# A change to a kernel

A Trainium2 kernel in raw Bass. Each change is traced through the code before it is run; then its result is given, and at the end why.

## The inputs

From the reference program:

~~~python
D_MODEL = 2048
BATCH = 1
SEQ = 256
DEPTH = 1
DEC_BATCH = 8
DEC_SEQ = 8
PAST_LEN = 1024
PAGE_SIZE = 128
N_HEADS = 16
HEAD_DIM = 64
KV_HEADS = 4
NSA_WIDTH = N_HEADS * HEAD_DIM
KV_WIDTH = KV_HEADS * HEAD_DIM
ROT_DIM = HEAD_DIM // 4
ROPE_THETA = 500000.0
L_CMP = 32
STRIDE = 16
CMP_R = L_CMP // STRIDE
CMP_HIDDEN = 128
L_SEL = 64
SEL_RATIO = L_SEL // STRIDE
SEL_INNER = (L_SEL - L_CMP) // STRIDE + 1
TOP_N = 16
WINDOW = 512
WIN_QB = 128
SEL_QB = 32
SGU_WIDTH = D_MODEL // 2
SGU_GROUPS = 8
SGU_GROUP_DIM = SGU_WIDTH // SGU_GROUPS
CHUNK = 128
MIX_WIDTH = NSA_WIDTH + SGU_WIDTH
IN_COLS = NSA_WIDTH + 6 * KV_WIDTH + 3 * N_HEADS + 2 * SGU_WIDTH
N_MEM = 256
MEM_HEADS = 4
MEM_HEAD_DIM = 128
MEM_WIDTH = MEM_HEADS * MEM_HEAD_DIM
N_GROUPS = 4
EXPERTS_PER_GROUP = 4
N_EXPERTS = N_GROUPS * EXPERTS_PER_GROUP
TOP_K_IN_GROUP = 2
EXPERT_FF = 512
EPS = 1e-6
NEG_INF = -1e30
BIG = 1e9
kernel_name = 'nsa_gmlp_hybrid_step'
~~~

The reference program's inputs, by name, type and shape:

~~~text
x_prompt: float32 [1, 256, 2048]
x_sample: float32 [8, 8, 2048]
cache_cmp_k: float32 [1, 80, 128, 4, 64]
cache_cmp_v: float32 [1, 80, 128, 4, 64]
cache_sel_k: float32 [1, 80, 128, 4, 64]
cache_sel_v: float32 [1, 80, 128, 4, 64]
cache_win_k: float32 [1, 8, 512, 4, 64]
cache_win_v: float32 [1, 8, 512, 4, 64]
cache_mem_k: float32 [1, 8, 256, 4, 128]
cache_mem_v: float32 [1, 8, 256, 4, 128]
page_table: int32 [8, 8]
mem_prompt: float32 [1, 256, 2048]
w_in: float32 [1, 2048, 4656]
g_attn_norm: float32 [1, 2048]
pe_cmp_k: float32 [1, 32, 64]
w_cmp_k1: float32 [1, 2048, 128]
w_cmp_k2: float32 [1, 128, 64]
pe_cmp_v: float32 [1, 32, 64]
w_cmp_v1: float32 [1, 2048, 128]
w_cmp_v2: float32 [1, 128, 64]
g_sgu_v: float32 [1, 1024]
w_sgu: float32 [1, 8, 128, 128]
b_sgu: float32 [1, 8, 128]
g_nsa_out: float32 [1, 1024]
g_sgu_out: float32 [1, 1024]
w_out: float32 [1, 2048, 2048]
g_mem_norm: float32 [1, 2048]
g_mem_src: float32 [1, 2048]
w_mem_q: float32 [1, 2048, 512]
w_mem_k: float32 [1, 2048, 512]
w_mem_v: float32 [1, 2048, 512]
w_mem_o: float32 [1, 512, 2048]
g_moe_norm: float32 [1, 2048]
w_router_group: float32 [1, 2048, 4]
w_router_expert: float32 [1, 2048, 16]
w_exp_gate: float32 [1, 16, 2048, 512]
w_exp_up: float32 [1, 16, 2048, 512]
w_exp_down: float32 [1, 16, 512, 2048]
g_final: float32 [2048]
~~~

## The kernel

This version passes the check below. Parts that the changes do not touch are left out, as marked.

~~~python
from contextlib import ExitStack, contextmanager
import concourse.bass as bass
import numpy as np
from concourse import mybir
F32 = mybir.dt.float32
I32 = mybir.dt.int32
ALU = mybir.AluOpType
ACT = mybir.ActivationFunctionType
AX = mybir.AxisListType.X
D = 2048
P = 128
KC = D // P
# ... lines 13 to 92 left out
        "before": np.tile((np.arange(NE)[None, :] < np.arange(NE)[:, None]).reshape(1, -1) * 1.0, (P, 1)),
# ... lines 94 to 111 left out
        self.sem, self.n, self.turn, self.eng = sem, 0, 0, None
# ... lines 113 to 121 left out
        start, self.turn = self.n, i * per
        yield
        assert self.n - start == per, self.n - start
        self.n, self.turn = start + turns * per, 0
def trunk(nc, A, out, scratch, const_at):
    top = ExitStack()
    with top:
# ... lines 129 to 160 left out
        w_view = lambda name: A[name][0].rearrange("(p c) n -> p c n", c=KC)
# ... lines 162 to 167 left out
        def gather_cmp(pool, turn):
            u, i = turn % 2, turn // 2
            pool.indirect_dma_start(out=raw[:, u, :], out_offset=None,
                                    in_=A[("cache_cmp_k", "cache_cmp_v")[u]][0].rearrange("p (n s) g d -> (p n) (s g d)", s=STRIDE),
# ... lines 172 to 190 left out
        with ExitStack() as scope:
            mem_x = sb(scope, "mem_x", [P, 2, D])
            x0 = sb(scope, "x0", [P, TILES, D])
            hn = sb(scope, "hn", [P, 3, D])
# ... lines 195 to 209 left out
            with nc.Block() as block:
                @block.sync
                def _(sp):
                    sp.dma_start(mem_x[:, 0, :], A["mem_prompt"][0, 0:P]).then_inc(mem_loaded[0], 16)
                    sp.dma_start(const[:, 0:P], A["const"][:, 0:P]).then_inc(first_loaded, 16)
                    sp.dma_start(gain_src[:, :], A["g_mem_src"][0].rearrange("(p c) -> p c", c=KC)).then_inc(first_loaded, 16)
                    sp.dma_start(mem_x[:, 1, :], A["mem_prompt"][0, P:2 * P]).then_inc(mem_loaded[1], 16)
                    for q in range(4):
                        sp.dma_start(wbuf[0][:, 4 * q:4 * q + 4, :], w_view("w_mem_k")[:, 4 * q:4 * q + 4, :]).then_inc(wk_loaded[q], 16)
                    for r in range(2):
                        sp.dma_start(x0[:, r, :], A["x_prompt"][0, r * P:(r + 1) * P, :]).then_inc(x_loaded[r], 16)
                    sp.dma_start(x0[0:NS, 2, :], A["x_sample"].rearrange("b t n -> (b t) n")).then_inc(x_loaded[2], 16)
                    sp.dma_start(gain_attn[:, :], A["g_attn_norm"][0].rearrange("(p c) -> p c", c=KC)).then_inc(gain_loaded, 16)
                    sp.dma_start(wbuf[1][:, :, :], w_view("w_mem_v")).then_inc(wv_loaded, 16)
                    sp.dma_start(const[:, GAP_END:], A["const"][:, GAP_END:]).then_inc(const_loaded, 16)
                    for dst, src in ((gain_mem, "g_mem_norm"), (gain_moe, "g_moe_norm")):
                        sp.dma_start(dst[:, :], A[src][0].rearrange("(p c) -> p c", c=KC)).then_inc(const_loaded, 16)
                    sp.dma_start(gain_mix[0:64, :], A["g_nsa_out"][0].rearrange("(p c) -> p c", c=KC)).then_inc(const_loaded, 16)
                    sp.dma_start(gain_mix[64:128, :], A["g_sgu_out"][0].rearrange("(p c) -> p c", c=KC)).then_inc(const_loaded, 16)
                    sp.dma_start(pages_T[:, :], A["page_table"].rearrange("(i u) n -> (u n) i", u=2), allow_slow_non_contiguous=True).then_inc(pages_in, 16)
# ... lines 230 to 246 left out
                def _(dve):
                    own = dve_steps.on(dve)
                    def normalise(k):
# ... lines 250 to 252 left out
                        dve.tensor_scalar(v, v, 1.0 / D, EPS, ALU.mult, ALU.add).then_inc(scaled, 1)
# ... lines 254 to 277 left out
                def _(pe):
                    def turn(k):
# ... lines 280 to 283 left out
                        for j in range(4):
                            for y in range(4):
                                mm = pe.transpose(bank[T_BANKS[k][j]][:, y * P:y * P + rows], of[:, 4 * j + y:D:KC], ident[0:rows, 0:rows])
# ... lines 287 to 315 left out
        with ExitStack() as scope:
# ... lines 317 to 369 left out
            with nc.Block() as block:
                @block.sync
                def _(sp):
# ... lines 373 to 397 left out
                    sp.dma_start(vgain[:, :], A["g_sgu_v"][0].partition_broadcast(P)).then_inc(vgain_loaded, 16)
                    for r in range(2):
                        store(out["mem_v_p"][0, 0, r * P:(r + 1) * P].rearrange("r h d -> r (h d)"), mem_kv[:, r, MW:2 * MW])
                    for n in range(1, NT_IN):
# ... lines 402 to 419 left out
                        if n == V1:
                            for u, kind in enumerate("kv"):
                                sp.dma_start(w1[:, u, :, :], A[f"w_cmp_{kind}1"][0].rearrange("(m p) h -> p m h", p=P)).then_inc(cw_loaded, 16)
                                sp.dma_start(pe_rows[0:KC, u, :], A[f"pe_cmp_{kind}"][0].rearrange("(m l) d -> m (l d)", m=KC)).then_inc(cw_loaded, 16)
                            for h in range(2):
                                sp.dma_start(w2k[:, HD * h:HD * h + HD], A["w_cmp_k2"][0]).then_inc(cw_loaded, 16)
                            sp.dma_start(w2v[:, :], A["w_cmp_v2"][0]).then_inc(cw_loaded, 16)
# ... lines 427 to 516 left out
                def _(act):
                    own = act_steps.on(act)
                    act.wait_ge(blank_q, 2)
                    def copy_windows(b):
                        for cache, dst in (("cache_win_k", "win_k_s"), ("cache_win_v", "win_v_s")):
                            act.dma_start(out[dst][0, b, 0:WIN - NT].rearrange("(s t) g d -> s (t g d)", s=NT),
                                          A[cache][0, b, NT:WIN].rearrange("(s t) g d -> s (t g d)", s=NT)).then_inc(window_out, 16)
# ... lines 524 to 694 left out
        def ids_of(sp, b):
            return [sp.value_load(pages[0:1, b * NPG + j:b * NPG + j + 1], min_val=0, max_val=A["cache_sel_k"].shape[1] - 1)
                    for j in range(NPG)]
        with ExitStack() as scope:
# ... lines 699 to 720 left out
            with nc.Block() as block:
                @block.sync
                def _(sp):
                    sp.dma_start(const[:, P:GAP_END], A["const"][:, P:GAP_END]).then_inc(pages_loaded, 16)
                    sp.dma_start(pages[:, :], A["page_table"].rearrange("b n -> (b n)").unsqueeze(0)).then_inc(pages_loaded, 16)
# ... lines 726 to 916 left out
        with ExitStack() as scope:
# ... lines 918 to 951 left out
            with nc.Block() as block:
                @block.sync
                def _(sp):
                    def load_keys(b, ids):
                        for m in range(3):
                            if b:
                                sp.wait_ge(k_turned[1], (b - 1) * 3 + m + 1)
                            for j in range(4 * m, min(4 * m + 4, NPG)):
                                sp.dma_start(k_in[:, j, :], A["cache_sel_k"][0, bass.ds(ids[j], 1)].rearrange("o p g d -> (o p) (g d)")).then_inc(k_loaded[m], 16)
                        sp.dma_start(k_in[:, NPG:12, :], A["cache_win_k"][0, b].rearrange("(n p) g d -> p n (g d)", p=P)).then_inc(k_loaded[2], 16)
                    def load_values(b, ids):
# ... lines 963 to 965 left out
                        for j in range(NPG):
                            sp.dma_start(to[:, j, :], A["cache_sel_v"][0, bass.ds(ids[j], 1)].rearrange("o p g d -> (o p) (g d)")).then_inc(done, 16)
                        sp.dma_start(to[:, NPG:12, :], A["cache_win_v"][0, b].rearrange("(n p) g d -> p n (g d)", p=P)).then_inc(done, 16)
# ... lines 969 to 1183 left out
        mix = mix_scope.enter_context(nc.sbuf_tensor("mix", [P, TILES, D], F32, side="right"))
        with ExitStack() as scope:
# ... lines 1186 to 1219 left out
            with nc.Block() as block:
                @block.sync
                def _(sp):
                    sp.dma_start(w_s, A["w_sgu"][0].rearrange("g t s -> t g s")).then_inc(ws_loaded, 16)
                    sp.dma_start(b_s[:, :], A["b_sgu"][0]).then_inc(ws_loaded, 16)
# ... lines 1225 to 1501 left out
        x = sb(top, "x", [P, TILES, D])
# ... lines 1503 to 1510 left out
        ring = nc.alloc_sbuf_tensor_at("ring", [P, 5, KC * 512], F32, offset=ring_at)
# ... lines 1512 to 1518 left out
        w_d = W[:, 1, :].rearrange("p (c n) -> p c n", n=D)
# ... lines 1520 to 1522 left out
        def gate_loads(e):
            g = A["w_exp_gate"][0, bass.ds(e, 1)].rearrange("o (p c) f -> (o p) c f", c=KC)
            w_g = ring[:, bass.ds(gate_unit(e), 1), :].rearrange("p o (c n) -> p (o c) n", n=FF)
            return [(w_g[:, quarter(q), :], g[:, quarter(q), :]) for q in range(4)]
        def up_loads(e):
            up = A["w_exp_up"][0, bass.ds(e, 1)].rearrange("o (p c) f -> (o p) c f", c=KC)
            return [(w_u[:, quarter(q), :], up[:, quarter(q), :]) for q in range(4)]
        def down_loads(e):
            d = A["w_exp_down"][0, bass.ds(e, 1)].rearrange("o (p c) n -> (o p) c n", c=4)
            return [(w_d[:, q, :], d[:, q, :]) for q in range(4)]
        with ExitStack() as scope:
# ... lines 1534 to 1541 left out
            w_o = W[:, 0, :].rearrange("p (c n) -> p c n", n=D)
            m_keyT = W[:, 1, :].rearrange("p (h b k) -> p h b k", h=MH, b=NB)
            hn_moe = W[:, 1, 0:TILES * D].rearrange("p (r n) -> p r n", n=D)
            o_rows = W[:, 1, TILES * D:TILES * D + 2 * MW].rearrange("p (m n) -> p m n", m=2)
            junk_moe = W[:, 1, TILES * D + 2 * MW:TILES * D + 3 * MW]
# ... lines 1547 to 1555 left out
            tiled = lambda name, b: A[name][0, b].rearrange("(k p) h d -> p k (h d)", p=P)
# ... lines 1557 to 1576 left out
            with nc.Block() as block:
                @block.sync
                def _(sp):
# ... lines 1580 to 1582 left out
                    sp.dma_start(x[:, 0:2, :], A["x_prompt"][0].rearrange("(r p) n -> p r n", p=P)).then_inc(x_again, 16)
                    sp.dma_start(x[0:NS, 2, :], A["x_sample"].rearrange("b t n -> (b t) n")).then_inc(x_again, 16)
# ... lines 1585 to 1593 left out
                    for a in range(0, 2 * TILES * P, P):
                        sp.dma_start(scratch["moe_y"][a:a + P].rearrange("p (n c) -> p n c", c=256),
                                     blank_rows[:, :].unsqueeze(1).to_broadcast([P, D // 256, 256])).then_inc(blank_stored, 16)
# ... lines 1597 to 1602 left out
                    for n in range(4):
                        sp.dma_start(w_o[:, :, 512 * n:512 * n + 512],
                                     A["w_mem_o"][0].rearrange("(c p) n -> p c n", p=P)[:, :, 512 * n:512 * n + 512]).then_inc(wo_loaded[n], 16)
# ... lines 1606 to 1626 left out
                def _(pe):
                    def turn(kind, r):
                        if kind != MIX or r:
                            pe.wait_ge(normed, TILES * kind + r)
                        for j in range(4):
# ... lines 1632 to 1634 left out
                            for c in range(4):
                                mm = pe.transpose(bank[T_BANKS[kind][j % 2]][:, c * P:c * P + ROWS[r]],
                                                  hn_of(kind, r)[:, 4 * j + c:D:KC], ident[0:ROWS[r], 0:ROWS[r]])
# ... lines 1638 to 1846 left out
                def _(dve):
# ... lines 1848 to 1862 left out
                    def stats(v, r):
# ... lines 1864 to 1866 left out
                        dve.tensor_scalar(ms[0:rows, v, r:r + 1], ms[0:rows, v, r:r + 1], 1.0 / D, EPS, ALU.mult, ALU.add).then_inc(scaled, 1)
# ... lines 1868 to 2056 left out
                    L(dve.tensor_tensor(both[:, :, :], sel[:, :, 0, :], sel[:, :, 1, :], ALU.add))
                    dve.tensor_tensor(both[:, :, :], both[:, :, :], wide(cst("valid"), NE), ALU.mult).then_inc(sel_ready, 1)
                    dve.wait_ge(g_exp, 1)
                    L(dve.reduce_sum(m[:, 1, :], eg[:, :, :], AX))
                    dve.wait_ge(e_exp, 1)
                    L(dve.tensor_scalar(m[:, 6, :], m[:, 5, :], 1.0, None, ALU.add))
                    L(dve.tensor_tensor(m[:, 6, :], m[:, 6, :], m[:, 1, :], ALU.mult))
                    L(dve.reciprocal(wts[:, :, 0], m[:, 6, :]))
                    L(dve.tensor_tensor(wts[:, :, 1], wts[:, :, 0], m[:, 5, :], ALU.mult))
                    dve.wait_ge(totals_made, 1)
                    selj = sel[:, :, :, :].rearrange("p r k e -> p (r k) e")
                    L(dve.tensor_tensor(over[:, :, :], bank[0][:, 0:NE].unsqueeze(2).to_broadcast([P, NE, 5]),
                                        cst("tile_over").unsqueeze(1).to_broadcast([P, NE, 5]), ALU.is_gt))
                    L(dve.reduce_sum(tiles[:, :], over[:, :, :], AX))
                    L(dve.tensor_tensor(prior[:, :, :], cst("before", to="p (e f) -> p e f", e=NE),
                                        tiles[:, :].unsqueeze(1).to_broadcast([P, NE, NE]), ALU.mult))
                    L(dve.reduce_sum(start_at[:, :], prior[:, :, :], AX))
                    dve.wait_ge(rank_made, 1)
                    for r in range(TILES):
                        ins = dve.tensor_tensor(pick[:, 0, 2 * r:2 * r + 2, :], bank[1][:, NE * r:NE * r + NE].unsqueeze(1).to_broadcast([P, 2, NE]),
                                                sel[:, r, :, :], ALU.mult)
                    dve.tensor_tensor(pick[:, 1], start_at[:, :].unsqueeze(1).to_broadcast([P, PAIRS, NE]), selj, ALU.mult)
                    dve.tensor_tensor(total[:, 0:1], start_at[0:1, NE - 1:NE], tiles[0:1, NE - 1:NE], ALU.add)
                    L(dve.tensor_tensor(owner[:, :, :], start_at[0:1, :].unsqueeze(1).to_broadcast([1, TURNS_MAX + 2, NE]),
                                        cst("turn_no")[0:1, :].unsqueeze(2).to_broadcast([1, TURNS_MAX + 2, NE]), ALU.is_le))
                    dve.reduce_sum(rank[:, 0:2, :], pick[:, :, :, :], AX)
                    dve.reduce_sum(owner_f[:, :], owner[:, :, :], AX)
                    L(dve.tensor_scalar(halves[:, :], cst("pair_no")[0:1, :], total[:, 0:1], None, ALU.is_lt))
                    dve.reduce_sum(total[:, 1:2], halves[:, :], AX)
                    dve.tensor_scalar(experts[:, :], owner_f[:, :], -1.0, None, ALU.add)
                    dve.tensor_scalar(ahead[:, :], owner_f[:, :], 1.0, float(NE - 1), ALU.add, ALU.min)
                    L(dve.tensor_tensor(past[:, :, :], rank[:, 0, :].unsqueeze(2).to_broadcast([P, PAIRS, 4]),
                                        cst("tile_over")[:, 1:5].unsqueeze(1).to_broadcast([P, PAIRS, 4]), ALU.is_ge))
                    dve.tensor_copy(pairs[:, 0:1], total[:, 1:2])
                    dve.tensor_scalar(pairs[:, 1:2], total[:, 1:2], -1.0, None, ALU.add)
                    L(dve.reduce_sum(rank[:, 2, :], past[:, :, :], AX))
                    L(dve.tensor_tensor(rank[:, 1, :], rank[:, 1, :], rank[:, 2, :], ALU.add))
                    dve.scalar_tensor_tensor(out=rank[:, 0, :], in0=rank[:, 2, :], scalar=-float(NS), in1=rank[:, 0, :], op0=ALU.mult, op1=ALU.add)
                    L(dve.tensor_tensor(turn_hot[:, :, :], rank[:, 1, :].unsqueeze(2).to_broadcast([P, PAIRS, TURNS_MAX + 2]),
                                        cst("turn_no").unsqueeze(1).to_broadcast([P, PAIRS, TURNS_MAX + 2]), ALU.is_equal))
                    dve.tensor_tensor(slot_hot[:, :, :], rank[:, 0, :].unsqueeze(2).to_broadcast([P, PAIRS, P]),
                                      cst("slot_no").unsqueeze(1).to_broadcast([P, PAIRS, P]), ALU.is_equal)
                    for v, value in enumerate((cst("token1"), cst("place1"), wts[:, :, :].rearrange("p r k -> p (r k)"))):
                        ins = dve.tensor_tensor(planes[:, :, v, :], turn_hot[:, :, :], value.unsqueeze(2).to_broadcast([P, PAIRS, TURNS_MAX + 2]), ALU.mult)
                    ins.then_inc(planes_ready, 1)
                    dve.wait_ge(table_made, 1)
                    table = bank[2][:, 0:3 * (TURNS_MAX + 2)].rearrange("p (v t) -> p v t", v=3)
                    dve.tensor_scalar(token_at[:, :], table[:, 0, :], -1.0, 0.0, ALU.add, ALU.max)
                    L(dve.tensor_scalar(blank[:, :], table[:, 1, :], 0.5, float(BLANK), ALU.is_lt, ALU.mult))
                    dve.tensor_copy(rows_at[:, 0:2, 0], token_at[:, 0:2])
                    dve.tensor_tensor(rows_at[:, 2:, 0], token_at[:, 2:], blank[:, 2:], ALU.add)
                    for h in range(2):
                        dve.scalar_tensor_tensor(out=rows_at[:, :, 1 + h], in0=table[:, 1, :], scalar=cst("lane")[:, h:h + 1], in1=blank[:, :],
                                                 op0=ALU.add, op1=ALU.add)
                    L(dve.tensor_copy(row_w[:, :], table[:, 2, :]))
        mixT_scope.close()
        with ExitStack() as scope:
            side = lambda name, shape, dt=F32: scope.enter_context(nc.sbuf_tensor(name, shape, dt, side="right"))
            hT = side("hT_e", [P, 2, KC, NS])
            gate = side("gate", [P, FF])
            from_row = side("from_row", [P, 2], I32)
            to_row = side("to_row", [P, 2, 2], I32)
            token = side("token", [P, 6])
            own_rows = side("own_rows", [P, 5, NS])
            to_ready = sem("e_to_ready")
            UP = slice(NS, P)
            rows_in = x[UP, 2, :]
            y = const[:, P:P + 2048].rearrange("p (u h n) -> p u h n", u=2, h=2)
            actT = const[:, P + 2048:P + 2048 + 4 * NS].rearrange("p (k r) -> p k r", k=4)
            pe_passed, slot_ready, h_turned, h_copied, silu_ready, act_ready, a_turned, a_copied, y_copied_a, y_copied_d, y_stored = (
                sem("e_" + n) for n in ("pe_passed", "slot_ready", "h_turned", "h_copied", "silu_ready", "act_ready", "a_turned", "a_copied",
                                        "y_copied_a", "y_copied_d", "y_stored"))
            gathered = sem("e_gathered")
            token_ready, token_split, own_ready, own_moved, pre_added, summed = (sem("e_" + n) for n in (
                "token_ready", "token_split", "own_ready", "own_moved", "pre_added", "summed"))
            junk = w_d[:, 0, :]
            ms = side("f_ms", [P, TILES])
            squared, scaled, rooted, ready, stored = (sem("f_" + n) for n in ("squared", "scaled", "rooted", "ready", "stored"))
            ORDER = [0, 1, 2]
            MOVED = {0: 2, 1: 0, 2: 2}
# ... lines 2137 to 2143 stand in the diff
                last = last_pair(eng)
                with eng.Fori(0, last) as i:
                    for u in range(2):
                        body(i * 2 + u, u, i)
                body(last * 2, 0, last)
                final(last * 2 + 1)
            with nc.Block() as block:
                @block.sync
                def _(sp):
                    expert_of = lambda turn: sp.value_load(experts[0:1, bass.ds(turn, 1)], min_val=0, max_val=NE - 1)
                    ahead_of = lambda turn: sp.value_load(ahead[0:1, bass.ds(turn, 1)], min_val=2, max_val=NE - 1)
                    n = sp.value_load(pairs[0:1, 0:1], min_val=NE // 2, max_val=TURNS_MAX // 2)
                    def load_up(turn, e, previous):
                        for q, (dst, src) in enumerate(up_loads(e)):
                            sp.wait_ge(gu_used[q], turn)
                            sp.dma_start(dst, src, cond=(e > previous)).then_inc(u_loaded[q], 16)
                    def load_down(turn, e, previous):
                        for q, (dst, src) in enumerate(down_loads(e)):
                            sp.wait_ge(d_used[q], turn)
                            sp.dma_start(dst, src, cond=(e > previous)).then_inc(d_loaded[q], 16)
                    def load_gate_ahead(turn):
                        following, before = ahead_of(turn), ahead_of(turn - 1)
                        for q, (dst, src) in enumerate(gate_loads(following)):
                            sp.wait_ge(g_loaded[q], turn * 16 + 32)
                            sp.dma_start(dst, src, cond=(following > before)).then_inc(g_loaded[q], 16)
# ... lines 2169 to 2177 stand in the diff
                    last = last_pair(sp)
                    for q in range(4):
                        sp.wait_ge(gu_used[q], last * 2 + 1)
                        sp.wait_ge(g_loaded[q], n * 32 + 32)
                    sp.wait_ge(y_stored, last * 64 + 32)
                    for r in ORDER:
                        rows = P if r < 2 else NS
# ... lines 2185 to 2191 stand in the diff
                        sp.dma_start(dst, x[0:(P if r < 2 else NS), r, :]).then_inc(stored, 16)
                    sp.wait_ge(stored, 16 * TILES)
                    sp.wait_ge(window_out, 32 * NB)
                @block.gpsimd
                def _(pool):
                    def gather(turn, u):
                        pool.tensor_copy(from_row[:, u:u + 1], rows_at[:, bass.ds(turn, 1), 0]).then_inc(slot_ready, 1)
                        pool.wait_ge(slot_ready, turn + 1)
                        pool.sem_inc(pool_passed, 1)
                        pool.indirect_dma_start(out=rows_in, out_offset=None, in_=scratch["hn"],
                                                in_offset=bass.IndirectOffsetOnAxis(ap=from_row[0:NS, u:u + 1], axis=0),
                                                bounds_check=SEQ + NS - 1, oob_is_err=False).then_inc(gathered, 16)
                    gather(0, 0)
                    y_rows = scratch["moe_y"].rearrange("r (n c) -> (r n) c", c=512)
                    def step(turn, u, i):
                        pool.wait_ge(h_turned, turn * 2 + 2)
                        gather(turn + 1, 1 - u)
                        pool.wait_ge(y_stored, turn * 32)
                        pool.tensor_copy(to_row[:, u, :], rows_at[:, bass.ds(turn, 1), 1:3].rearrange("p o c -> p (o c)")).then_inc(to_ready, 1)
                        pool.wait_ge(to_ready, turn + 1)
                        pool.wait_ge(y_copied_a, turn + 1)
                        pool.wait_ge(y_copied_d, turn + 1)
                        pool.sem_inc(pool_passed, 1)
                        for h in range(2):
                            pool.indirect_dma_start(out=y_rows, out_offset=bass.IndirectOffsetOnAxis(ap=to_row[:, u, h:h + 1], axis=0),
                                                    in_=y[:, u, h, :], in_offset=None, bounds_check=8 * TILES * P - 1, oob_is_err=False).then_inc(y_stored, 16)
                    def final(turn):
                        pool.tensor_copy(token[:, 0:1], rows_at[:, bass.ds(turn, 1), 0]).then_inc(token_ready, 1)
                        pool.wait_ge(h_turned, turn * 2 + 2)
                        gather(turn + 1, 0)
                    turns(pool, step, final)
                    pool.wait_ge(gathered, 16)
                @block.tensor
                def _(pe):
                    def turn_rows(turn):
                        pe.wait_ge(gathered, turn * 16 + 16)
                        pe.sem_inc(pe_passed, 1)
                        for h in range(2):
                            for k in range(8):
                                mm = pe.transpose(bank[6 + h][:, k * NS:k * NS + NS], rows_in[:, 8 * h + k:D:KC], ident[UP, UP])
                            mm.then_inc(h_turned, 1)
                    def gate_up(turn, u, e):
                        w_g = ring[:, bass.ds(gate_unit(e), 1), :].rearrange("p o (c n) -> p (o c) n", n=FF)
                        pe.wait_ge(h_copied, turn * 2 + 2)
                        for q in range(4):
                            pe.wait_ge(g_loaded[q], turn * 16 + 16)
                            pe.wait_ge(u_loaded[q], turn * 16 + 16)
                            pe.sem_inc(pe_passed, 1)
                            for c in range(4 * q, 4 * q + 4):
                                pe.matmul(bank[4 + u][0:NS, :], hT[:, u, c, :], w_g[:, c, :], start=(c == 0), stop=(c == KC - 1))
                                mm = pe.matmul(bank[4 + u][UP, :], hT[:, u, c, :], w_u[:, c, :], start=(c == 0), stop=(c == KC - 1))
                            mm.then_inc(gu_used[q], 1)
                    def down(turn, u):
                        pe.wait_ge(act_ready, turn + 1)
                        pe.sem_inc(pe_passed, 1)
                        for k in range(4):
                            mm = pe.transpose(bank[5 - u][:, k * NS:k * NS + NS], gate[UP, k:FF:4], ident[UP, UP])
                        mm.then_inc(a_turned, 1)
                        pe.wait_ge(a_copied, turn + 1)
                        pe.wait_ge(y_copied_a, turn)
                        pe.wait_ge(y_copied_d, turn)
                        for q in range(4):
                            pe.wait_ge(d_loaded[q], turn * 16 + 16)
                            for n in range(4):
                                lane = slice(NS * (n % 2), NS * (n % 2) + NS)
                                mm = pe.matmul(bank[2 * u + n // 2][lane, :], actT[:, q, :], w_d[:, q, 512 * n:512 * n + 512], start=(q == 0), stop=(q == 3))
                            mm.then_inc(d_used[q], 1)
                    expert_of = lambda turn: pe.value_load(experts[0:1, bass.ds(turn, 1)], min_val=0, max_val=NE - 1)
                    last = pe.value_load(pairs[0:1, 1:2], min_val=NE // 2 - 1, max_val=TURNS_MAX // 2 - 1)
                    def between(turn, u):
                        turn_rows(turn + 1)
                        e = expert_of(turn + 1)
                        down(turn, u)
                        gate_up(turn + 1, 1 - u, e)
                    turn_rows(0)
                    gate_up(0, 0, expert_of(0))
                    with pe.Fori(0, last) as i:
                        for u in range(2):
                            between(i * 2 + u, u)
                    between(last * 2, 0)
# ... lines 2272 to 2312 left out
                def _(dve):
# ... lines 2314 to 2330 left out
                    def final(turn):
# ... lines 2332 to 2338 left out
                        for k, r in enumerate(ORDER):
                            rows = P if r < 2 else NS
                            dve.wait_ge(y_loaded[r], 32)
                            dve.tensor_tensor(x[0:rows, r, :], x[0:rows, r, :], y2[0][0:rows, r, :], ALU.add).then_inc(pre_added, 1)
                            dve.wait_ge(pre_added, 2 * k + 1)
                            dve.tensor_tensor(x[0:rows, r, :], x[0:rows, r, :], y2[1][0:rows, r, :], ALU.add).then_inc(pre_added, 1)
# ... lines 2345 to 2353 left out
                    def finish(k):
# ... lines 2355 to 2357 left out
                        dve.tensor_scalar(ms[rows, r:r + 1], ms[rows, r:r + 1], 1.0 / D, EPS, ALU.mult, ALU.add).then_inc(scaled, 1)
                        dve.wait_ge(rooted, k + 1)
                        own.link(dve.reciprocal(ms[rows, r:r + 1], ms[rows, r:r + 1]))
                        if k == 0:
                            dve.wait_ge(gf_loaded, 16)
                        dve.scalar_tensor_tensor(out=x[rows, r, :], in0=x[rows, r, :], scalar=ms[rows, r:r + 1], in1=gf[rows],
# ... lines 2364 to 2371 left out
_OUTS = [("y_p", (1, SEQ, D)), ("y_s", (NB, NT, D))] \
# ... lines 2373 to 2376 left out
_SCRATCH = {"gates": (NS, 48), "hn": (SEQ + NS, D), "slots": ((3 * NE + 1) * P, 4), "moe_y": (2 * TILES * P, D)}
# ... lines 2378 to 2394 left out
~~~

## The check

Each version is built for the chip and then run in the instruction-level simulator with its race detector on. The run must end, and the outputs must be finite and agree with the reference within bounds. A version can fail by a data race, a semaphore race, a deadlock, NaN or inf, wrong values, a read of memory that it has not written, or a refusal by the build. The simulator fills memory that was never written with NaN and refuses most reads of bytes that still belong to an earlier tile.

## Change 1, to the kernel above

~~~diff
--- before.py
+++ after.py
@@ -2137,7 +2137,7 @@
             gf_loaded = sem("f_gf_loaded")
             y_loaded = [sem(f"f_y_loaded{r}") for r in range(TILES)]
             y2 = [ring[:, unit, :].rearrange("p (r n) -> p r n", n=D) for unit in (gate_unit(NE - 3), gate_unit(NE - 2))]
-            gf = y2[0][:, 3, :]
+            gf = side("gf", [P, D])
             def last_pair(eng):
                 return eng.value_load(pairs[0:1, 1:2], min_val=NE // 2 - 1, max_val=TURNS_MAX // 2 - 1)
             def turns(eng, body, final):
@@ -2169,9 +2169,10 @@
                     def loads(turn):
                         e, previous = expert_of(turn), expert_of(turn - 1)
                         load_up(turn, e, previous)
+                        load_down(turn, e, previous)
                         load_gate_ahead(turn)
-                        load_down(turn, e, previous)
                     loads(1)
+                    sp.dma_start(gf[:, :], A["g_final"].partition_broadcast(P)).then_inc(gf_loaded, 16)
                     with sp.Fori(1, n) as i:
                         for u in range(2):
                             loads(i * 2 + u)
@@ -2185,7 +2186,6 @@
                         for k in range(2):
                             a = (k * TILES + r) * P
                             sp.dma_start(y2[k][0:rows, r, :], scratch["moe_y"][a:a + rows]).then_inc(y_loaded[r], 16)
-                    sp.dma_start(gf, A["g_final"].partition_broadcast(P)).then_inc(gf_loaded, 16)
                     for k, r in enumerate(ORDER):
                         sp.wait_ge(ready, k + 1)
                         dst = out["y_p"][0, r * P:(r + 1) * P] if r < 2 else out["y_s"].rearrange("b t n -> (b t) n")
~~~

### Trace

1. The hunks, in order.
 - `gf` stops being the AP `y2[0][:, 3, :]`, a spare quarter of one ring unit, and becomes a new right-side tensor `[P, D]` F32.
 - In `loads`, `load_down` moves ahead of `load_gate_ahead`. This touches `d_used`, `d_loaded` and `g_loaded`.
 - The `g_final` load into `gf` (`gf_loaded`, +16) is issued after `loads(1)`.
 - The old `g_final` load after the `y2` loads goes.

2. Does the swap close a cycle of waits? SP now runs `loads(1)` as up, down, gate ahead.
 - `load_up(1)` waits `gu_used[q]` >= 1, which `gate_up(0)` gives.
 - `load_down(1)` waits `d_used[q]` >= 1, from `down(0)`. PE's order is `turn_rows(1)`, `down(0)`, `gate_up(1)`. `down(0)` needs `d_loaded` >= 16, which an earlier load gives.
 - `gate_up(1)` needs `u_loaded` >= 32, issued before SP blocks, and `g_loaded` >= 32.
 - `load_gate_ahead(1)` waits `g_loaded[q]` >= 48, so three gate loads are already under way. Its increment makes 64, first needed on PE by `gate_up(3)`.

3. A middle trip, turn 5: up waits `gu_used` >= 5, down waits `d_used` >= 5 (`down(4)`), and the gate load raises `g_loaded` to 128, wanted by `gate_up(7)`. `down(4)` precedes `gate_up(5)` on PE and needs `d_loaded` >= 80, raised by `loads(4)`. On the last trips SP waits for work that PE does before anything depending on the later gate load. No cycle is formed.

4. Can the later gate load overwrite a live unit? `ahead` is expert + 2, capped at NE - 1, and the load follows `load_up`'s waits on all four `gu_used[q]`, as before. The swap only delays it, so the ordering of that write is no weaker.

5. Who writes `gf` before its read? The new DMA covers all 128 partitions and 2048 columns and raises `gf_loaded` to 16. DVE's `dve.wait_ge(gf_loaded, 16)` stands before the `scalar_tensor_tensor` with `in1=gf[rows]`. One DMA owns the semaphore. The former home needed the ring to be finished; the new bytes do not depend on the ring. The early issue is therefore ordered by its own wait.

6. Is there room for the new tensor? It takes 2048 * 4 = 8192 bytes per partition. The live tensors with printed shapes, in bytes per partition (NS = 8 * 8 = 64, TILES = 3):
 - `ring` [P, 5, 16*512]: 5 * 8192 * 4 = 163840.
 - `x` [P, 3, 2048]: 24576. Sum 188416.
 - `const`, at least through `actT`'s end, 128 + 2048 + 256 = 2432 columns: 9728. Sum 198144.
 - `hT` [P, 2, 16, 64]: 8192. Sum 206336.
 - `gate` [P, 512]: 2048. Sum 208384.
 - `own_rows` [P, 5, 64]: 1280. Sum 209664.
 - `from_row` 8, `to_row` 16, `token` 24, `ms` 12 (this one also right side): 60. Sum 209724.

7. The Trainium skill's SBUF page gives 224 KiB active per partition and about 208 KiB usable after 16 KiB of descriptor scratch, that is 212992 bytes. Before the change the printed floor leaves about 3 KiB. The unlisted remainder (`rows_at`, `row_w`, the `const` tail with `before`'s 256 columns and `slot_no`'s 128, and others) comes on top. Those two tables alone take 1536 bytes if they lie past the gap, which still agrees with a passing kernel.

8. After the change the floor is 209724 + 8192 = 217916 bytes, 4924 above 212992, with the hidden tensors not yet counted. Could any of the summed tensors overlap by design? `ring` is placed by `alloc_sbuf_tensor_at` at `ring_at`, a value set in left-out lines. Yet `w_g`, `w_u` and `w_d` in it are live in the same loop as `x` (`rows_in`), `const` (`y`, `actT`), `hT` and `gate`, so none of these can share bytes with it. The five units are filled: three gates rotating, one up, one down. The ring, `x`, `const`, `hT` and `gate` in the sum are alive together.

9. Could the tensor avoid the limit some other way? It enters `scope` through `side("gf", [P, D])`, an ordinary right-side SBUF allocation alive for the whole block. Closing `mixT_scope` freed space before this scope, but the sum above includes nothing from it. Only a limit of the full 224 KiB (229376 bytes) would admit it, which would ignore the descriptor scratch that indirect DMAs on the GPSIMD queue use.

10. The reorder and the semaphores hold. The growth in SBUF does not: the sum exceeds the usable space by nearly 5 KiB before the unseen tensors. Allocation comes before any execution, so the expected first failure is a refusal for lack of space.

Verdict before the run: the build refuses it (chance of passing: 7 in 100).

### Result

The version failed with a data race.

~~~text
RaceCondition: Single-core race (core 0)
WRITE(gf) without proper synchronization with prior op WRITE(ring_6543) that updates e_g_loaded2 to 64, but this WRITE only waited on e_g_loaded2 >= 48 since its last clear or decrement (36 increments before that are not counted). Both are SDMA packets (numbered per (queue, engine) ring, over the whole run, in the order their producers registered them): prior is packets on HWDGE queue of SP (qSPDynamicHW) engines 0,1,2,3,4,5,6,7,8,9,10,11,12,13,14,15 (#328 on engine 0); current is packets on HWDGE queue of SP (qSPDynamicHW) engines 0,1,2,3,4,5,6,7,8,9,10,11,12,13,14,15 (#330 on engine 0): same [cut]
Prior Instruction I-8242 :  SP DMACopy out=[dt.float32@ring_6543_set:R[SP_tmp_8230][[40960, 128], [1, 2048]], R64[SP_bcreg0_lo:SP_bcreg0_hi]] in=[dt.float32@in_w_exp_gate_set:R[SP_tmp_8240][[8192, 128], [1, 2048]], R64[SP_bcreg0_lo:SP_bcreg0_hi]] queue=qSPDynamicHW mode=Copy oob_is_err=False cce_op=AluOpType.bypass single_packet=False ant_dge_precooked=True  update:S[e_g_loaded2]+=16
Current Instruction I-8261 :  SP DMACopy out=[dt.float32@gf_set:[[2048, 128], [1, 2048]]] in=[dt.float32@in_g_final_set:[[0, 128], [1, 2048]]] queue=qSPDynamicHW mode=Copy oob_is_err=True cce_op=AluOpType.bypass single_packet=False ant_dge_precooked=True  update:S[f_gf_loaded]+=16
~~~

## Why change 1 failed

Another version passed the same check. Against the failing version:

~~~diff
--- before.py
+++ after.py
@@ -2137,7 +2137,7 @@
             gf_loaded = sem("f_gf_loaded")
             y_loaded = [sem(f"f_y_loaded{r}") for r in range(TILES)]
             y2 = [ring[:, unit, :].rearrange("p (r n) -> p r n", n=D) for unit in (gate_unit(NE - 3), gate_unit(NE - 2))]
-            gf = side("gf", [P, D])
+            gf = y2[0][:, 3, :]
             def last_pair(eng):
                 return eng.value_load(pairs[0:1, 1:2], min_val=NE // 2 - 1, max_val=TURNS_MAX // 2 - 1)
             def turns(eng, body, final):
@@ -2169,10 +2169,9 @@
                     def loads(turn):
                         e, previous = expert_of(turn), expert_of(turn - 1)
                         load_up(turn, e, previous)
+                        load_gate_ahead(turn)
                         load_down(turn, e, previous)
-                        load_gate_ahead(turn)
                     loads(1)
-                    sp.dma_start(gf[:, :], A["g_final"].partition_broadcast(P)).then_inc(gf_loaded, 16)
                     with sp.Fori(1, n) as i:
                         for u in range(2):
                             loads(i * 2 + u)
@@ -2183,9 +2182,13 @@
                     sp.wait_ge(y_stored, last * 64 + 32)
                     for r in ORDER:
                         rows = P if r < 2 else NS
+                        if r == 2:
+                            sp.wait_ge(y_loaded[1], 32)
                         for k in range(2):
                             a = (k * TILES + r) * P
                             sp.dma_start(y2[k][0:rows, r, :], scratch["moe_y"][a:a + rows]).then_inc(y_loaded[r], 16)
+                    sp.wait_ge(y_loaded[2], 32)
+                    sp.dma_start(gf, A["g_final"].partition_broadcast(P)).then_inc(gf_loaded, 16)
                     for k, r in enumerate(ORDER):
                         sp.wait_ge(ready, k + 1)
                         dst = out["y_p"][0, r * P:(r + 1) * P] if r < 2 else out["y_s"].rearrange("b t n -> (b t) n")
~~~

The message names two SP DMAs that write the same bytes. I-8242 is the quarter-2 gate load of `load_gate_ahead(1)`. I-8261 is `sp.dma_start(gf[:, :], ...)`, issued right after `loads(1)`.

So the tensor from `gf = side("gf", [P, D])` lies over part of `ring`, which `alloc_sbuf_tensor_at` pins at the explicit `offset=ring_at`. The build accepted that overlap. The exact addresses are not printed; the shared bytes follow from the message.

For turn 1 SP waited `turn * 16 + 32` = 48. The gate load then raises `e_g_loaded2` to 64, and nothing waits for 64 before the `gf` write.

The rule, from the Trainium skill's DMA page, is that two DMAs on one queue are not ordered; only the full completion semaphore orders them.

The repair returns `gf` to `y2[0][:, 3, :]`, drops the early load and reissues it after the final `gu_used` and `g_loaded` waits. That cures it. The same placement and those waits protected the first kernel. The restored order in `loads` and the `y_loaded` waits are not needed for this pair.

A chip would be harmed: gate weights and `gf` share bytes, so even an ordered pair would leave one of them overwritten (not run).

The trace in hindsight. Step 5 went wrong: "the new bytes do not depend on the ring". It took a new name for new memory. Step 10 then turned the shortage into "a refusal for lack of space", assuming that the builder checks a right-side tensor against one placed by offset. Step 9's "Only a limit of the full 224 KiB (229376 bytes) would admit it" is false for the same reason: the build admitted `gf` over bytes of `ring`. Step 10's "The reorder and the semaphores hold" is false for the `gf` write: the wait on `gf_loaded` that step 5 cites orders DVE's read after that DMA, not that DMA after the gate load.

The trace's own figures recount correctly: 209724 + 8192 = 217916, which is 4924 over 212992. The printed `ring = nc.alloc_sbuf_tensor_at("ring", ..., offset=ring_at)` showed a pinned tensor. With no room left, the question was whose bytes `gf` would take and what orders its DMA against them. The gate load just ahead of it, waiting only 48 and raising 64, gives the unordered pair.

Step 8's "none of these can share bytes" states what correctness requires, not what the allocator enforces. Steps 2 to 4 on the swap agree with the printed waits; the result reports only this race from turn 1, so it neither confirms nor contradicts them.

To carry over. When a change moves a buffer out of a spare slice into a fresh SBUF tensor beside one pinned at an explicit offset, a space total that overflows can mean silent overlap; check the DMA writes of the two for a completion wait between them.
